# A change to a kernel

A Trainium2 kernel in raw Bass. Each change is traced through the code before it is run; then its result is given, and at the end why.

## The inputs

From the reference program:

~~~python
D_MODEL = 1024
BATCH = 1
SEQ = 2048
DEPTH = 1
DEC_BATCH = 8
DEC_SEQ = 4
PAST_LEN = 1024
PAGE_SIZE = 128
HEAD_DIM = 64
HEADS_PER_GROUP = 4
WINDOWS = (128, 512, 2048)
DILATIONS = (1, 4, 16)
N_HEADS = HEADS_PER_GROUP * len(WINDOWS)
ATTN_W = N_HEADS * HEAD_DIM
ATTN_OUT_W = HEADS_PER_GROUP * HEAD_DIM
BLOCK = 128
POOL_WINDOWS = (2, 4, 8, 16)
POOL_GROUPS = len(POOL_WINDOWS)
POOL_GW = 128
POOL_W = POOL_GROUPS * POOL_GW
POOL_STATE = max(POOL_WINDOWS) - 1
N_EXPERT_GROUPS = 4
EXPERTS_PER_GROUP = 8
N_EXPERTS = N_EXPERT_GROUPS * EXPERTS_PER_GROUP
TOP_K = 2
D_EXPERT = 512
MOE_BLOCK = 128
IN_W = 3 * ATTN_W + POOL_W + 2 * D_MODEL
NEG = -1e30
EPS = 1e-6
kernel_name = "hybrid_dilated_pool_hmoe_step"
_drawn_inputs = setup_inputs
def setup_inputs(seed: int = 0) -> dict:
    key = jax.random.key(seed)
    ks = iter(jax.random.split(key, 32))
    def nrm(shape, scale=1.0):
        return jax.random.normal(next(ks), shape, jnp.float32) * scale
    inp = {}
    inp['x_prompt'] = nrm((BATCH, SEQ, D_MODEL))
    inp['x_sample'] = nrm((DEC_BATCH, DEC_SEQ, D_MODEL))
    for w in WINDOWS:
        lb = min(w, PAST_LEN)
        inp['cache_k_w%d' % w] = nrm((DEC_BATCH, lb, HEADS_PER_GROUP, HEAD_DIM))
        inp['cache_v_w%d' % w] = nrm((DEC_BATCH, lb, HEADS_PER_GROUP, HEAD_DIM))
    inp['state_pool'] = nrm((DEC_BATCH, POOL_STATE, POOL_W))
    inp['ln1'] = 1.0 + nrm((D_MODEL,), 0.02)
    inp['w_in'] = nrm((D_MODEL, IN_W), D_MODEL ** -0.5)
    inp['q_gain'] = 1.0 + nrm((N_HEADS, HEAD_DIM), 0.02)
    inp['k_gain'] = 1.0 + nrm((N_HEADS, HEAD_DIM), 0.02)
    inp['pool_lin'] = nrm((POOL_GROUPS, POOL_GW, POOL_GW), POOL_GW ** -0.5)
    inp['pool_scale'] = 1.0 + nrm((POOL_W,), 0.02)
    inp['w_pa'] = nrm((ATTN_OUT_W, D_MODEL), ATTN_OUT_W ** -0.5)
    inp['w_pb'] = nrm((POOL_W, D_MODEL), POOL_W ** -0.5)
    inp['w_o'] = nrm((D_MODEL, D_MODEL), D_MODEL ** -0.5)
    inp['ln2'] = 1.0 + nrm((D_MODEL,), 0.02)
    inp['w_rg'] = nrm((D_MODEL, N_EXPERT_GROUPS), D_MODEL ** -0.5)
    inp['b_rg'] = nrm((N_EXPERT_GROUPS,), 0.01)
    inp['w_re'] = nrm((D_MODEL, N_EXPERTS), D_MODEL ** -0.5)
    inp['b_re'] = nrm((N_EXPERTS,), 0.01)
    inp['w_gate'] = nrm((N_EXPERTS, D_MODEL, D_EXPERT), D_MODEL ** -0.5)
    inp['w_up'] = nrm((N_EXPERTS, D_MODEL, D_EXPERT), D_MODEL ** -0.5)
    inp['w_down'] = nrm((N_EXPERTS, D_EXPERT, D_MODEL), D_EXPERT ** -0.5)
    return inp
def setup_inputs(seed=0):
    import zlib
    import numpy as np
    out = dict(_drawn_inputs(seed))
    spreads = {}
    factors = {'q_gain': 6.253,
     'k_gain': 2.842,
     'pool_scale': 3.072,
     'b_rg': 17.379,
     'ln2': 3.197,
     'b_re': 8.0}
    for name, (base, spread) in spreads.items():
        noise = np.random.default_rng([zlib.crc32(name.encode()), seed]).standard_normal(out[name].shape)
        drawn = base * np.exp(spread * noise) if base else spread * noise
        out[name] = __import__('jax').numpy.asarray(drawn.astype(out[name].dtype))
    for name, factor in factors.items():
        out[name] = (out[name] * factor).astype(out[name].dtype)
    return out
~~~

## The kernel

This version passes the check below. Parts that the changes do not touch are left out, as marked.

~~~python
from contextlib import ExitStack
import concourse.bass as bass
from concourse import mybir
F32 = mybir.dt.float32
F32R = mybir.dt.float32r
I32 = mybir.dt.int32
U32 = mybir.dt.uint32
ACT = mybir.ActivationFunctionType
ALU = mybir.AluOpType
AX = mybir.AxisListType
P = 128
D = 1024
KC = D // P
SEQ, DEC_B, DEC_S = 2048, 8, 4
NS = DEC_B * DEC_S
TILES = SEQ // P + 1
ROWS = TILES * P
HD, HG = 64, 4
GW = HG * HD
NG = 3
AW = NG * GW
# ... lines 22 to 37 left out
def by_twos(eng, n, body, peeled=1):
    for t in range(2 * peeled):
        body(t, t % 2, t // 2)
    if n // 2 > peeled:
        with eng.Fori(peeled, n // 2) as j:
# ... lines 43 to 46 left out
def rows(t):
    return bass.ds(t * P, P)
def wait_apart(eng, sem, count, done):
    if not isinstance(count, int) or count > 0:
        eng.wait_ge(*done)
        eng.wait_ge(sem, count)
# ... lines 53 to 59 left out
    def sem(self, name):
        self.sems.append(self.ctx.enter_context(self.nc.semaphore(f"{self.stage}_{name}")))
        return self.sems[-1]
# ... lines 63 to 70 left out
def norm_and_turn(nc, x, ln1, ident_in, xT):
    with ExitStack() as ctx:
# ... lines 73 to 87 left out
        squared = m.sem("squared")
        rooted = m.sem("rooted")
        inverted = m.sem("inverted")
        normed = m.sem("normed")
        turns = m.sem("turns")
        hi_done = m.sem("hi_done")
        lo_done = m.sem("lo_done")
        stored = [m.pool_sem(f"stored{s}") for s in range(2)]
        block = m.block()
        @block.sync
        def _(sp):
            sp.dma_start(lnrow[:, :], ln1[None, :].partition_broadcast(P)).then_inc(consts_in, 16)
            sp.dma_start(ident[:, :], ident_in).then_inc(consts_in, 16)
            def load(t, s, k):
                if not (isinstance(t, int) and t < 2):
                    sp.wait_ge(normed, t - 1)
                sp.dma_start(xin[:, s, :], x[rows(t), :]).then_inc(x_in[s], 16)
            by_twos(sp, TILES, load)
        @block.gpsimd
        def _(pool):
            pool.memset(eps[:, :], EPS).then_inc(eps_set, 1)
            def store(t, s, k):
                pool.wait_ge(lo_done, t + 1)
                pool.dma_start(xT[t].rearrange("p a c n -> p a (c n)"), split[:, s, :, :].bitcast(F32)).then_inc(stored[s], 16)
            by_twos(pool, TILES, store)
            pool.wait_ge(stored[0], 16 * (TILES - TILES // 2))
            pool.wait_ge(stored[1], 16 * (TILES // 2))
        @block.scalar
        def _(act):
            act.wait_ge(eps_set, 1)
            def root(t, s, k):
                act.wait_ge(x_in[s], 16 * k + 16)
                if not (isinstance(t, int) and t < 2):
                    act.wait_ge(normed, t - 1)
                act.activation(junk[:, :], xin[:, s, :], ACT.Square, accum_out=ss[:, s:s + 1]).then_inc(squared, 1)
                act.wait_ge(squared, t + 1)
                act.activation(rms[:, s:s + 1], ss[:, s:s + 1], ACT.Sqrt, bias=eps[:, 0:1],
                               scale=1.0 / D).then_inc(rooted, 1)
            def step(t, s, k):
                if not (isinstance(t, int) and t == TILES - 1):
                    root(t + 1, 1 - s, k + s)
                act.wait_ge(turns, t + 1)
                if not (isinstance(t, int) and t < 2):
                    act.wait_ge(stored[s], 16 * k)
                act.activation(split[:, s, 0, :].rearrange("p (b n) -> p b n", b=2), turned[:, s, :, :],
                               ACT.Copy).then_inc(hi_done, 1)
            root(0, 0, 0)
            by_twos(act, TILES, step)
        @block.vector
        def _(dve):
            dve.wait_ge(consts_in, 32)
            def norm(t, s):
                dve.wait_ge(rooted, t + 1)
                dve.reciprocal(rstd[:, s:s + 1], rms[:, s:s + 1]).then_inc(inverted, 1)
                dve.wait_ge(inverted, t + 1)
                if not (isinstance(t, int) and t < 2):
                    dve.wait_ge(turns, t - 1)
                dve.scalar_tensor_tensor(xn[:, s, :], xin[:, s, :], rstd[:, s:s + 1], lnrow[:, :],
                                         ALU.mult, ALU.mult).then_inc(normed, 1)
            def step(t, s, k):
                if not (isinstance(t, int) and t == TILES - 1):
                    norm(t + 1, 1 - s)
                dve.wait_ge(hi_done, t + 1)
                dve.tensor_tensor(split[:, s, 1, :].rearrange("p (b n) -> p b n", b=2), turned[:, s, :, :],
                                  split[:, s, 0, :].bitcast(F32).rearrange("p (b n) -> p b n", b=2),
                                  ALU.subtract).then_inc(lo_done, 1)
            norm(0, 0)
            by_twos(dve, TILES, step)
        @block.tensor
        def _(pe):
            pe.wait_ge(consts_in, 32)
            def step(t, s, k):
                pe.wait_ge(normed, t + 1)
                if not (isinstance(t, int) and t < 2):
                    pe.wait_ge(lo_done, t - 1)
                for c in range(KC):
                    last = pe.transpose(turned[:, s, c // 4, (c % 4) * P:(c % 4 + 1) * P],
                                        xn[:, s, c * P:(c + 1) * P], ident[:, :])
                last.then_inc(turns, 1)
            by_twos(pe, TILES, step)
# ... lines 168 to 174 stand in the diff
        w_raw = m.sb("w_raw", [P, KC, D])
        w_hi = [m.sb(f"w_hi{i}", [P, KC, D], F32R) for i in range(2)]
        w_lo = [m.sb(f"w_lo{i}", [P, KC, D], F32R) for i in range(2)]
        xs = m.sb("xs", [P, 2, 2, KC, P], F32R)
        out = m.sb("out", [P, 2, D])
        sq = m.sb("sq", [P, AW])
        gain = m.sb("gain", [P, 2, AW])
        eps = m.sb("eps", [P, 1])
        ss = m.sb("ss", [P, heads])
        rms = m.sb("rms", [P, heads])
        rstd = m.sb("rstd", [P, heads])
        acc = m.ps("acc", [P, 2, 2, 512])
        consts_in = m.sem("consts_in")
        eps_set = m.sem("eps_set")
        w_first = [m.pool_sem(f"w_first{c}") for c in range(KC)]
        w_loaded = m.pool_sem("w_loaded")
        w_hi_done = m.sem("w_hi_done")
        w_lo_done = m.sem("w_lo_done")
        x_loaded = [m.sem(f"x_loaded{s}") for s in range(2)]
        copied = m.sem("copied")
        products = m.sem("products")
        squared = m.sem("squared")
        summed = m.sem("summed")
        rooted = m.sem("rooted")
        inverted = m.sem("inverted")
        scaled = m.sem("scaled")
        left_psum = m.sem("left_psum")
        ready = m.sem("ready")
        stored = [m.pool_sem(f"stored{s}") for s in range(2)]
# ... lines 204 to 221 stand in the diff
                by_twos(sp, TILES, load)
            sp.wait_ge(copied, 16 * (TILES - 1) * len(groups))
        @block.gpsimd
        def _(pool):
            pool.memset(eps[:, :], EPS).then_inc(eps_set, 1)
            def load_w(g):
                _, col, nb = groups[g]
                for c in range(KC):
                    if g:
                        pool.wait_ge(w_lo_done, KC * (g - 1) + c + 1)
                    pool.dma_start(w_raw[:, c, 0:2 * nb], w_in[c * P:(c + 1) * P, col:col + 2 * nb]).then_inc(w_loaded if g else w_first[c], 16)
            load_w(0)
            for g in range(len(groups)):
# ... lines 235 to 248 stand in the diff
                w, cs = width(g), bass.ds(c, 1)
                act.activation(w_hi[g % 2][:, cs, 0:w], w_raw[:, cs, 0:w], ACT.Copy).then_inc(w_hi_done, 1)
            act.wait_ge(eps_set, 1)
            for c in range(KC):
                act.wait_ge(w_first[c], 16)
                split_w(0, c)
# ... lines 255 to 269 stand in the diff
                        split_w(g + 1, k)
                by_twos(act, TILES, tile)
        @block.vector
        def _(dve):
            def split_w(g, c):
                w, cs = width(g), bass.ds(c, 1)
                dve.wait_ge(w_hi_done, c + (KC * g + 1))
                dve.tensor_tensor(w_lo[g % 2][:, cs, 0:w], w_raw[:, cs, 0:w], w_hi[g % 2][:, cs, 0:w].bitcast(F32),
                                  ALU.subtract).then_inc(w_lo_done, 1)
            dve.wait_ge(consts_in, 32)
            for c in range(KC):
                split_w(0, c)
# ... lines 282 to 300 stand in the diff
                    by_twos(dve, TILES, tile)
                elif g + 1 < len(groups):
                    for c in range(KC):
                        split_w(g + 1, c)
        @block.tensor
        def _(pe):
            for g, (name, _, nb) in enumerate(groups):
                hi, lo = w_hi[g % 2], w_lo[g % 2]
# ... lines 309 to 323 stand in the diff
def wait(eng, sem, count):
    if not isinstance(count, int) or count > 0:
        eng.wait_ge(sem, count)
def by_fours(eng, n, body, peel_last=False):
    for s in range(4):
        body(s, s, 0)
    with eng.Fori(1, n // 4 - peel_last) as j:
        for s in range(4):
            body(j * 4 + s, s, j)
    if peel_last:
        for s in range(4):
            body(n - 4 + s, s, n // 4 - 1)
def prompt_attention(nc, z, att, ident_in, bias_in):
    NB = SEQ // P
    steps = NB * NG
    with ExitStack() as ctx:
        m = Memory(nc, ctx, "attn")
        ident = m.sb("ident", [P, P])
        bias = m.sb("bias", [P, NG + 1, HG, 2 * P])
        bias1 = m.sb("bias1", [P, HG, 2 * P])
        q = m.sb("q", [P, 4, GW])
        k = m.sb("k", [P, 4, 2, GW])
        v = m.sb("v", [P, 4, 2, GW])
        qkT = m.sb("qkT", [P, 2, 6, P])
        sc = m.sb("sc", [P, 2, HG, 2 * P])
        pr = m.sb("pr", [P, 2, HG, 2 * P])
        prT = m.sb("prT", [P, 2, HG, 2, P])
        nmax = m.sb("nmax", [P, 4, HG])
        out = m.sb("out", [P, 4, HG, HD + 2])
        ps_turn = m.ps("turn", [P, 2, 512])
        ps_sc = m.ps("sc_ps", [P, HG, 2 * P])
        ps_prT = m.ps("prT_ps", [P, HG, 2, P])
        ps_o = m.ps("o_ps", [P, 2, 512])
        consts_in = m.sem("consts_in")
        qk_in = [m.sem(f"qk_in{s}") for s in range(4)]
        v_in = [m.sem(f"v_in{s}") for s in range(4)]
        qk_turned = m.sem("qk_turned")
        qk_copied = m.sem("qk_copied")
        scored = m.sem("scored")
        biased = m.sem("biased")
        maxed = m.sem("maxed")
        negated = m.sem("negated")
        exped = m.sem("exped")
        p_turned = m.sem("p_turned")
        p_copied_act = m.sem("p_copied_act")
        p_copied_dve = m.sem("p_copied_dve")
        weighted = m.sem("weighted")
        o_copied = m.sem("o_copied")
        stored = [m.pool_sem(f"stored{s}") for s in range(4)]
        block = m.block()
        def nk(g):
            return 1 if g == 2 else 2
        def view(name, g):
            a = z[name][:, g * GW:(g + 1) * GW]
            return a.rearrange("(l r) c -> r l c", r=DIL[g])
        def place(g, i):
            if DIL[g] == NB:
                return i, 0, 0
            if g == 0:
                return 0, i * P, (max(i - 1, 0) * P if isinstance(i, int) else (i - 1) * P)
            if isinstance(i, int):
                return i % DIL[g], i // DIL[g] * P, max(i // DIL[g] - 1, 0) * P
            return i[1], i[0] * P, (i[0] - 1) * P
        def all_blocks(eng, body):
            for g in range(NG):
                def one(t, s, j, g=g):
                    i = t if isinstance(t, int) or g != 1 else (j, s)
                    body(g, g * NB + t, s, g * (NB // 4) + j, i)
                by_fours(eng, NB, one, peel_last=(g == NG - 1))
        @block.sync
        def _(sp):
            sp.dma_start(ident[:, :], ident_in).then_inc(consts_in, 16)
            sp.dma_start(bias[:, :, :, :], bias_in[0:NG + 1].rearrange("g p h k -> p g h k")).then_inc(consts_in, 16)
            sp.dma_start(bias1[:, :, :], bias_in[NG + 1]).then_inc(consts_in, 16)
            def load(g, n, s, j, i):
                r, own, former = place(g, i)
                wait(sp, qk_turned, n - 3)
                wait_apart(sp, weighted, n - 3, (consts_in, 48))
                qv, kv, vv = view("q", g), view("k", g), view("v", g)
                sp.dma_start(q[:, s, :], qv[r, bass.ds(own, P), :]).then_inc(qk_in[s], 16)
# ... lines 404 to 409 left out
        def _(pool):
            def store(g, n, s, j, i):
# ... lines 412 to 414 left out
                pool.dma_start(dst[r, bass.ds(own, P), :], out[:, s, :, :].rearrange("p h e -> p (h e)")).then_inc(stored[s], 16)
            all_blocks(pool, store)
            for s in range(4):
                pool.wait_ge(stored[s], 16 * steps // 4)
        @block.tensor
        def _(pe):
# ... lines 421 to 456 left out
            def step(g, n, s, j, i):
                first = isinstance(i, int) and i < 2
                gb = g - 1 if first else g
                sb_, jb = (s + 2) % 4, (j if s >= 2 else j - 1)
                if not (isinstance(n, int) and n < 2):
                    turn_p(gb, n - 2, sb_)
                scores(g, n, s)
                sn, jn = (s + 1) % 4, (j if s < 3 else j + 1)
                if not (isinstance(n, int) and n == steps - 1):
                    turn_qk(g, n + 1, sn, jn)
                if not (isinstance(n, int) and n < 2):
                    weigh_v(gb, n - 2, sb_, jb)
# ... lines 469 to 473 left out
        def _(dve):
# ... lines 475 to 483 left out
            def step(g, n, s, j, i):
                gb = g - 1 if isinstance(i, int) and i < 2 else g
                if not (isinstance(n, int) and n < 2):
                    copy_p(gb, n - 2, (s + 2) % 4)
                b = 2 - nk(g)
                table = bias[:, g, :, b * P:2 * P]
                if g == 0 and isinstance(i, int) and i == 0:
                    table = bias[:, NG, :, :]
                if g == 1 and isinstance(i, int) and i < DIL[1]:
# ... lines 493 to 495 left out
                dve.scalar_tensor_tensor(sc[:, s % 2, :, b * P:2 * P], ps_sc[:, :, b * P:2 * P], HD ** -0.5,
                                         table, ALU.mult, ALU.add).then_inc(biased, 1)
                dve.wait_ge(biased, n + 1)
                wait(dve, stored[s], 16 * j)
# ... lines 500 to 502 left out
                dve.tensor_scalar(nmax[:, s, :], out[:, s, :, HD], -1.0, None, ALU.mult).then_inc(negated, 1)
                if not (isinstance(n, int) and n < 2):
# ... lines 505 to 510 left out
        def _(act):
            def copy_p(g, n, s):
# ... lines 513 to 515 left out
                act.activation(prT[:, s % 2, 0:2, b:2, :], ps_prT[:, 0:2, b:2, :], ACT.Copy).then_inc(p_copied_act, 1)
            def copy_qk(n, s):
                act.wait_ge(qk_turned, n + 1)
                wait(act, scored, n - 1)
                act.activation(qkT[:, s % 2, :, :].rearrange("p (a x) n -> p a (x n)", a=2), ps_turn[:, :, 0:3 * P],
                               ACT.Copy).then_inc(qk_copied, 1)
            copy_qk(0, 0)
            def step(g, n, s, j, i):
                gb = g - 1 if isinstance(i, int) and i < 2 else g
                if not (isinstance(n, int) and n < 2):
                    copy_p(gb, n - 2, (s + 2) % 4)
                if not (isinstance(n, int) and n == steps - 1):
# ... lines 528 to 536 left out
def sample_and_pooling(nc, z, att, caches_kv, joined, sbias_in, state, pool_lin, pool_scale, ident_in, inv_count_in, poolT):
# ... lines 538 to 541 left out
    with ExitStack() as ctx:
# ... lines 543 to 602 left out
        def _(sp):
# ... lines 604 to 609 left out
            def load(t, s, j):
                wait(sp, turned, t - 3)
                sp.dma_start(u[:, s, :], z["u"][rows(t), :]).then_inc(u_in[s], 16)
# ... lines 613 to 673 left out
        def _(act):
# ... lines 675 to 679 left out
            def copy(t, s, k):
                act.wait_ge(turned, t + 1)
                act.activation(uT[:, :, bass.ds(t * P + PAD, P)], ps_turn[:, s, :, :], ACT.Copy).then_inc(copied, 1)
# ... lines 683 to 688 left out
            for g in range(PG):
                last = act.activation(ext[:, g, :, PSTATE:EXT], ps_turn[:, 0, g, 0:NS].rearrange("p (b s) -> p b s", b=DEC_B), ACT.Copy)
            last.then_inc(copied, 1)
            act.wait_ge(turned, TILES + 1)
            for g in range(PG):
                last = act.activation(ext[:, g, :, 0:PSTATE], ps_turn[:, 1, g, 0:DEC_B * PSTATE].rearrange("p (b t) -> p b t", b=DEC_B), ACT.Copy)
# ... lines 695 to 697 left out
            def next_hi():
                nonlocal n_jobs
                for n in range(n_jobs, min(n_jobs + 2, len(jobs))):
# ... lines 701 to 705 left out
                    act.activation(res_hi[:, n % 2, 0:b - a], ps_lin[:, n % 2, 0:b - a], ACT.Copy, scale=scale[:, g:g + 1]).then_inc(hi_done, 1)
# ... lines 707 to 720 left out
        def _(dve):
            n_jobs = 0
            def next_lo():
                nonlocal n_jobs
                for n in range(n_jobs, min(n_jobs + 2, len(jobs))):
# ... lines 726 to 729 left out
                    dve.scalar_tensor_tensor(res_lo[:, n % 2, 0:b - a], ps_lin[:, n % 2, 0:b - a], scale[:, g:g + 1],
                                             res_hi[:, n % 2, 0:b - a].bitcast(F32), ALU.mult, ALU.subtract).then_inc(lo_done, 1)
                n_jobs = min(n_jobs + 2, len(jobs))
            def products(o):
# ... lines 734 to 736 left out
            def scores(o):
                g, n, pr = products(o)
                dve.wait_ge(k_in, seen[g])
                dve.tensor_tensor(pr, keys[:, 0:n, :], q[:, g, :][:, None, :].broadcast_to([P, n, HD]), ALU.mult).then_inc(k_read, 1)
# ... lines 741 to 744 left out
                dve.scalar_tensor_tensor(sc[:, 0:n], sc[:, 0:n], HD ** -0.5, sbias[:, g, 0:n], ALU.mult, ALU.add).then_inc(steps, 1)
# ... lines 746 to 748 left out
                dve.tensor_scalar(nmax[:, :], att_out[:, g, HD:HD + 1], -1.0, None, ALU.mult).then_inc(negated, 1)
            def weigh(o):
                g, n, pr = products(o)
                dve.wait_ge(v_in, seen[g])
                dve.wait_ge(exped, o + 1)
                dve.tensor_tensor(pr, values[:, 0:n, :], ex[:, 0:n, None].broadcast_to([P, n, HD]), ALU.mult).then_inc(v_read, 1)
# ... lines 755 to 769 left out
            def means(g):
# ... lines 771 to 782 left out
                own_step(dve.tensor_tensor(head[:, g, :], src[:, PAD:2 * PAD], inv[:, g, :], ALU.mult))
                own_step(dve.scalar_tensor_tensor(zT[:, g, 0:SEQ], src[:, PAD:W], 1.0 / w, uT[:, g, PAD:W], ALU.mult, ALU.subtract))
                own_step(dve.scalar_tensor_tensor(zT[:, g, SEQ:SEQ + NS].rearrange("p (b s) -> p b s", b=DEC_B), esrc[:, :, PSTATE:EXT], 1.0 / w,
                                                  ext[:, g, :, PSTATE:EXT], ALU.mult, ALU.subtract))
# ... lines 787 to 798 left out
def merge_and_route(nc, x, z, att, poolT, w_pa, w_pb, w_o, ln2, w_rg, b_rg, w_re, b_re, ident_in, h_out, xn_out, logits_out):
    NL = EG + NE
    with ExitStack() as ctx:
# ... lines 802 to 841 left out
        x_loaded = [m.sem(f"x_loaded{s}") for s in range(2)]
# ... lines 843 to 863 left out
        normed = m.sem("normed")
# ... lines 865 to 872 left out
        def there(t):
            return not isinstance(t, int) or 0 <= t < TILES
        w_rows = [(w_pa, c) for c in range(KA)] + [(w_pb, c) for c in range(KP)] + [(w_o, c) for c in range(KC)]
        @block.sync
        def _(sp):
# ... lines 878 to 886 left out
            def load(t, s, k):
                wait_apart(sp, a_mixed, t - 1, (consts_in, 96))
                sp.dma_start(a_in[:, s].rearrange("p g h e -> p g (h e)"), att[:, rows(t), :].rearrange("g p e -> p g e")).then_inc(a_loaded[s], 16)
# ... lines 890 to 892 left out
                sp.dma_start(gates[:, 0, :], z["ga"][rows(t), :]).then_inc(g_loaded, 16)
                sp.dma_start(gates[:, 1, :], z["gb"][rows(t), :]).then_inc(g_loaded, 16)
                wait_apart(sp, normed, t - 1, (consts_in, 96))
                if not (isinstance(t, int) and t < 2):
                    wait_apart(sp, h_stored[s], 16 * k, (consts_in, 96))
                sp.dma_start(xh[:, s, :], x[rows(t), :]).then_inc(x_loaded[s], 16)
            by_twos(sp, TILES, load)
        @block.gpsimd
        def _(pool):
            pool.memset(eps[:, :], EPS).then_inc(eps_set, 1)
            def store(t, s, k):
                wait_apart(pool, h_done, t + 1, (eps_set, 1))
                pool.dma_start(h_out[rows(t), :], xh[:, s, :]).then_inc(h_stored[s], 16)
                wait_apart(pool, normed, t + 1, (eps_set, 1))
                pool.dma_start(xn_out[rows(t), :], xn[:, :]).then_inc(n_stored, 16)
                wait_apart(pool, l_done, t + 1, (eps_set, 1))
                pool.dma_start(logits_out[rows(t), :], logits[:, s, :]).then_inc(l_stored, 16)
# ... lines 910 to 915 left out
        def _(pe):
# ... lines 917 to 931 left out
            def step(t, s, k):
# ... lines 933 to 951 left out
                if there(t - 2):
                    pe.wait_ge(normed, t - 1)
# ... lines 954 to 965 left out
        def _(act):
            act.wait_ge(eps_set, 1)
            for i in range(KW):
                act.wait_ge(w_in_sem[i % 2], 16 * (i // 2 + 1))
                act.activation(w_hi[:, i, :], w_raw[:, i % 2, :], ACT.Copy).then_inc(w_hi_done, 1)
# ... lines 971 to 980 left out
            def step(t, s, k):
                if there(t - 1):
                    act.wait_ge(m_turned, t)
                    wait(act, o_product, t - 1)
                    act.activation(mT[:, 0, :, :].rearrange("p (b c) n -> p b (c n)", b=2), ps_turn[:, :, :], ACT.Copy).then_inc(m_hi, 1)
                if there(t):
                    act.wait_ge(a_turned, t + 1)
                    wait(act, a_product, t)
                    act.activation(aT[:, 0, :, :].rearrange("p c n -> p (c n)"), ps_turn[:, 0, 0:GW], ACT.Copy).then_inc(a_hi, 1)
                if there(t) and there(t + 1):
                    weigh(t + 1)
                if there(t - 2):
                    act.wait_ge(n_turned, t - 1)
                    wait(act, l_product, t - 2)
                    act.activation(xnT[:, :, :].rearrange("p (b c) n -> p b (c n)", b=2), ps_turn[:, :, :], ACT.Copy).then_inc(n_copied, 1)
# ... lines 996 to 1001 left out
        def _(dve):
# ... lines 1003 to 1006 left out
            def combine(t, s, k):
# ... lines 1008 to 1014 left out
                dve.tensor_tensor(a[:, :, :, HD + 1], a[:, :, :, HD + 1], wt[:, :, :], ALU.mult).then_inc(own, 1)
# ... lines 1016 to 1020 left out
                dve.tensor_tensor(wt[:, :, :], wt[:, :, :], den[:, None, :].broadcast_to([P, NG, HG]), ALU.mult).then_inc(own, 1)
                dve.wait_ge(own, 5 * t + 4)
                for g in range(NG):
                    last = dve.tensor_tensor(a[:, g, :, 0:HD], a[:, g, :, 0:HD], wt[:, g, :, None].broadcast_to([P, HG, HD]), ALU.mult)
# ... lines 1025 to 1036 left out
            def step(t, s, k):
# ... lines 1038 to 1041 left out
                if there(t):
                    dve.wait_ge(g_loaded, 32 * (t + 1))
                    dve.wait_ge(p_product, t + 1)
                    dve.tensor_tensor(halves(gates[:, 1, :]), halves(gates[:, 1, :]), ps_p[:, :, :], ALU.mult).then_inc(gated, 1)
# ... lines 1046 to 1048 left out
                if there(t):
                    dve.wait_ge(a_product, t + 1)
                    dve.tensor_tensor(halves(gates[:, 0, :]), halves(gates[:, 0, :]), ps_a[:, :, :], ALU.mult).then_inc(gated, 1)
# ... lines 1052 to 1054 left out
                if there(t - 1):
                    dve.wait_ge(o_product, t)
                    dve.wait_ge(x_loaded[1 - s], 16 * (k + s))
# ... lines 1058 to 1062 left out
                if there(t - 1):
# ... lines 1064 to 1068 left out
                    dve.scalar_tensor_tensor(xn[:, :], xh[:, 1 - s, :], rstd[:, 0:1], lnrow[:, :], ALU.mult, ALU.mult).then_inc(normed, 1)
# ... lines 1070 to 1072 left out
def routing(nc, logits_in, a, slots, weight_out, counts_out, over_out, pairs):
    PADT, PADE = 16, 16
    with ExitStack() as ctx:
# ... lines 1076 to 1078 left out
        before = m.sb("before", [P, P])
# ... lines 1080 to 1122 left out
        stored = m.sem("stored")
        block = m.block()
        @block.sync
        def _(sp):
            for dst, src in ((lg[:, :, :], logits_in.rearrange("(t p) n -> p t n", p=P)), (ones[:, :], a["ones"]),
                             (before[:, :], a["before"]), (real[:, :], a["real"]), (first_g[:, :], a["first_group"]),
# ... lines 1129 to 1131 left out
            sp.dma_start(weight_out.rearrange("(t p) k -> p t k", p=P), weight[:, :, :], allow_slow_non_contiguous=True).then_inc(stored, 16)
            sp.dma_start(over_out, owner_i[0:1, :]).then_inc(stored, 16)
            sp.dma_start(counts_out, total_i[0:1, :, :].rearrange("p a e -> p (a e)")).then_inc(stored, 16)
            sp.wait_ge(stored, 48)
# ... lines 1136 to 1162 left out
        def _(pe):
            pe.wait_ge(loaded, 144)
            pe.wait_ge(chosen, 1)
            for i, (a0, b0) in enumerate(((0, HALF), (HALF, TILES))):
# ... lines 1167 to 1169 left out
                last = pe.matmul(ps_rank[:, i, 0:w], before[:, :], flat, start=True, stop=True)
            last.then_inc(counted, 1)
        @block.vector
        def _(dve):
# ... lines 1174 to 1183 left out
            def pick_first(out, values, best, order, n, scratch):
                then(dve.tensor_tensor(out, values, over(best, n), ALU.is_equal))
                then(dve.tensor_tensor(out, out, table(order, n), ALU.mult))
# ... lines 1187 to 1194 left out
            then(dve.tensor_scalar(g4[2][:, :, :], g4[0][:, :, :], 1.0, 1e30, ALU.subtract, ALU.mult))
            for g in range(EG):
                here = slice(g * EPG, (g + 1) * EPG)
                then(dve.tensor_tensor(el[:, :, here], lg[:, :, EG + g * EPG:EG + (g + 1) * EPG], over(g4[0][:, :, g], EPG), ALU.mult))
# ... lines 1199 to 1201 left out
            then(dve.scalar_tensor_tensor(tmp[:, :, :], e1[:, :, :], -3e38, el[:, :, :], ALU.mult, ALU.add))
# ... lines 1203 to 1205 left out
            then(dve.tensor_tensor(e1[:, :, :], e1[:, :, :], over(real[:, :], NE), ALU.mult))
            then(dve.tensor_tensor(e2[:, :, :], e2[:, :, :], over(real[:, :], NE), ALU.mult))
# ... lines 1208 to 1210 left out
            then(dve.scalar_tensor_tensor(t1[6][:, :], t1[5][:, :], 1.0, t1[4][:, :], ALU.add, ALU.mult))
            then(dve.reciprocal(weight[:, :, 0], t1[6][:, :]))
            then(dve.tensor_tensor(weight[:, :, 1], weight[:, :, 0], t1[5][:, :], ALU.mult))
# ... lines 1214 to 1247 left out
            then(dve.tensor_scalar(start[:, :], start[:, :], float(P), float((NE - 1) * 2 * P), ALU.mult, ALU.add))
            then(dve.tensor_tensor(start[:, :], start[:, :], base[:, :], ALU.subtract))
            then(dve.tensor_tensor(beyond[:, :, :], beyond[:, :, :], table(start[:, :], NE), ALU.mult))
            then(dve.tensor_tensor(where[:, :, :], where[:, :, :], beyond[:, :, :], ALU.add))
            for k, e in enumerate((e1, e2)):
                then(dve.tensor_tensor(tmp[:, :, :], where[:, :, :], e[:, :, :], ALU.mult))
# ... lines 1254 to 1261 left out
def experts(nc, xn, slots, counts_in, w_gate, w_up, w_down, ident_in, y_tok):
    U = 12
    with ExitStack() as ctx:
# ... lines 1265 to 1287 left out
        class Kind:
            def __init__(self, f, number):
                self.number = number
                self.xg = m.sb(f"xg_{f}", [P, D])
                self.xT = m.sb(f"xT_{f}", [P, 2, KC, P], F32R)
# ... lines 1293 to 1308 left out
                self.stored = m.pool_sem(f"stored_{f}")
# ... lines 1310 to 1312 left out
        def loop(eng, body):
            body(0, 0, 0)
            body(1, 1, 0)
            with eng.Fori(1, NE // 2 - 1) as j:
# ... lines 1317 to 1320 left out
        def x_blocks(eng, e):
            return eng.value_load(counts[0:1, bass.ds(e + NE, 1)], min_val=1, max_val=NE)
        def is_last(e):
            return isinstance(e, int) and e == NE - 1
        def if_x(eng, e, do, otherwise):
            count = eng.value_load(counts[0:1, bass.ds(e, 1)], min_val=0, max_val=SEQ + NS)
            with eng.If(count > P):
                do()
            with eng.Else():
                otherwise()
        def x_then_m(eng, run_x, skip_x, run_m):
            def one(e, s, k):
                if_x(eng, e, lambda: run_x(e), lambda: skip_x(e))
                run_m(e)
            loop(eng, one)
# ... lines 1336 to 1352 left out
        def _(pool):
# ... lines 1354 to 1363 left out
            def scatter(B, e, s):
                pool.wait_ge(B.y_copied, e + 1)
                pool.sem_inc(passed, 1)
                pool.indirect_dma_start(out=y_tok, out_offset=bass.IndirectOffsetOnAxis(ap=rows_out[:, s, B.number:B.number + 1], axis=0),
                                        in_=B.y[:, :], in_offset=None).then_inc(B.stored, 16)
            def step(e, s, k):
# ... lines 1370 to 1380 left out
                wait(pool, M.stored, 16 * e)
                pick(rows_out, e, s, 1, e * 2 + 3 - is_last(e))
                pool.sem_inc(passed, 1)
                with pool.If(this_has_x):
                    scatter(X, e, s)
                    pool.wait_ge(X.stored, 16 * x_blocks(pool, e))
# ... lines 1387 to 1395 left out
            pool.wait_ge(M.stored, 16 * NE)
# ... lines 1397 to 1404 left out
        def _(pe):
# ... lines 1406 to 1411 left out
            def gate_up(B, e, i):
                half = i // 4
                wait(pe, w_lo, U * e + i + 1)
                for c in (2 * (i % 4), 2 * (i % 4) + 1):
                    for n, (part, w) in enumerate(((0, gu_hi), (0, gu_lo), (1, gu_hi))):
                        last = pe.matmul(ps_gu[:, half, :, :].rearrange("p a n -> p (a n)"), B.xT[:, part, c, :],
# ... lines 1418 to 1470 left out
        def _(act):
            def split_hi(e, i):
# ... lines 1473 to 1475 left out
                act.activation(hi, raw, ACT.Copy).then_inc(w_hi, 1)
            def x_hi(B, e):
                act.wait_ge(B.x_turned, e + 1)
                wait(act, B.used, U * (e - 1) + 8)
                act.activation(B.xT[:, 0].rearrange("p (b c) n -> p b (c n)", b=2), ps_turn[:, :, :], ACT.Copy).then_inc(B.x_hi, 1)
            def sigmoid(B, e, half):
                act.wait_ge(B.used, U * e + 4 * half + 4)
                wait(act, B.hidden, 2 * e - 1 + half)
                act.activation(B.sig[:, half, :], ps_gu[:, half, 0, :], ACT.Sigmoid).then_inc(B.sigged, 1)
            def h_hi(B, e, half):
                act.wait_ge(B.h_turned, 2 * e + half + 1)
                wait(act, B.used, U * e)
                act.activation(B.hT[:, 0, 2 * half:2 * half + 2, :].rearrange("p c n -> p (c n)"), ps_h[:, half, 0:2 * P],
                               ACT.Copy).then_inc(B.h_hi, 1)
            def store_y(B, e):
# ... lines 1491 to 1493 left out
                else:
                    wait(act, M.stored, 16 * e)
                act.activation(B.y[:, :].rearrange("p (b n) -> p b n", b=2), ps_y[:, :, :], ACT.Copy).then_inc(B.y_copied, 1)
# ... lines 1497 to 1538 left out
        def _(dve):
# ... lines 1540 to 1543 left out
            def x_lo(B, e):
                dve.wait_ge(B.x_hi, e + 1)
                dve.tensor_tensor(B.xT[:, 1].rearrange("p (b c) n -> p b (c n)", b=2), ps_turn[:, :, :],
                                  B.xT[:, 0].bitcast(F32).rearrange("p (b c) n -> p b (c n)", b=2), ALU.subtract).then_inc(B.x_lo, 1)
            def hidden(B, e, half):
                dve.wait_ge(B.sigged, 2 * e + half + 1)
                wait(dve, B.h_turned, 2 * e - 1 + half)
                dve.tensor_tensor(B.hid[:, half, :], B.sig[:, half, :], ps_gu[:, half, 0, :], ALU.mult).then_inc(B.gated, 1)
                dve.wait_ge(B.gated, 2 * e + half + 1)
                dve.tensor_tensor(B.hid[:, half, :], B.hid[:, half, :], ps_gu[:, half, 1, :], ALU.mult).then_inc(B.hidden, 1)
# ... lines 1554 to 1597 left out
def expert_overflow(nc, xn, slots, over_in, w_gate, w_up, w_down, ident_in, y_tok):
    with ExitStack() as ctx:
# ... lines 1600 to 1630 left out
        stored = m.pool_sem("stored")
        block = m.block()
        def each(eng, body):
            eng.wait_ge(consts_in, 32)
            n = eng.value_load(over[0:1, 0:1], min_val=0, max_val=OVER)
            with eng.If(n > 0):
                with eng.Fori(0, OVER) as j:
                    body(j)
            with eng.Else():
                eng.wait_ge(consts_in, 32)
# ... lines 1641 to 1651 left out
        def _(pool):
# ... lines 1653 to 1656 left out
            with pool.If(n > 0):
                with pool.Fori(0, OVER // 2) as k:
                    for half in range(2):
# ... lines 1660 to 1666 left out
                        pool.indirect_dma_start(out=y_tok, out_offset=bass.IndirectOffsetOnAxis(ap=idx[:, half, 1:2], axis=0),
                                                in_=y[:, :], in_offset=None).then_inc(stored, 16)
                        pool.wait_ge(stored, 16 * j + 16)
# ... lines 1670 to 1696 left out
        def _(act):
            act.sem_inc(fresh, 1)
            def step(j):
                act.wait_ge(x_turned, j + 1)
                act.activation(xgT[:, :, :].rearrange("p (b c) n -> p b (c n)", b=2), ps_turn[:, :, :], ACT.Copy).then_inc(x_copied, 1)
                act.wait_ge(gu_done, j + 1)
                act.activation(hid[:, 0, :], ps_gu[:, 0, :], ACT.Sigmoid).then_inc(sigged, 1)
                act.wait_ge(h_turned, j + 1)
                act.activation(hidT[:, :, :].rearrange("p c n -> p (c n)"), ps_turn[:, 0, :], ACT.Copy).then_inc(h_copied, 1)
                act.wait_ge(y_done, j + 1)
                act.activation(y[:, :].rearrange("p (b n) -> p b n", b=2), ps_y[:, :, :], ACT.Copy).then_inc(y_copied, 1)
                act.wait_ge(stored, 16 * j + 16)
# ... lines 1709 to 1711 left out
        def _(dve):
            def step(j):
                dve.wait_ge(sigged, j + 1)
                dve.tensor_tensor(hid[:, 1, :], hid[:, 0, :], ps_gu[:, 0, :], ALU.mult).then_inc(gated, 1)
                dve.wait_ge(gated, j + 1)
                dve.tensor_tensor(hid[:, 1, :], hid[:, 1, :], ps_gu[:, 1, :], ALU.mult).then_inc(hidden, 1)
            each(dve, step)
def add_results(nc, h, y_tok, weight_in, y_prompt, y_sample):
    with ExitStack() as ctx:
        m = Memory(nc, ctx, "final")
        SLOTS = 3
# ... lines 1723 to 1730 left out
        stored = [m.sem(f"stored{s}") for s in range(SLOTS)]
# ... lines 1732 to 1745 left out
        def _(dve):
            dve.wait_ge(loaded, 16)
            for t in range(TILES):
                s, n = t % SLOTS, n_rows(t)
                dve.wait_ge(tile_in[s], 48 * (t // SLOTS + 1))
                wait(dve, stored[s], 16 * (t // SLOTS))
                dve.scalar_tensor_tensor(out[0:n, s, :], ys[0:n, s, 0, :], weight[0:n, t, 0:1], ht[0:n, s, :], ALU.mult, ALU.add).then_inc(one, 1)
                dve.wait_ge(one, t + 1)
                dve.scalar_tensor_tensor(out[0:n, s, :], ys[0:n, s, 1, :], weight[0:n, t, 1:2], out[0:n, s, :], ALU.mult, ALU.add).then_inc(two, 1)
        @block.scalar
        def _(act):
            for t in range(TILES):
                s = t % SLOTS
                act.wait_ge(two, t + 1)
                if t < TILES - 1:
                    act.dma_start(y_prompt[t * P:(t + 1) * P, :], out[:, s, :]).then_inc(stored[s], 16)
                else:
                    act.dma_start(y_sample, out[0:NS, s, :]).then_inc(stored[s], 16)
            for s in range(SLOTS):
                act.wait_ge(stored[s], 16 * ((TILES + SLOTS - 1 - s) // SLOTS))
# ... lines 1766 to 1787 left out
def build(nc, a, outs):
    def dram(name, shape, dt=F32):
        return nc.dram_tensor(name, shape, dt).ap()
    xT = dram("xT", [TILES, P, 2, KC, P])
    z = {n: dram("z_" + n, [ROWS, w]) for n, w in (("q", AW), ("k", AW), ("v", AW), ("u", PW), ("ga", D), ("gb", D))}
# ... lines 1793 to 1804 left out
    norm_and_turn(nc, a["x"], a["ln1"], a["ident"], xT)
    project(nc, xT, a["w_in"], a["q_gain"], a["k_gain"], z, kept_rows(a, outs))
# ... lines 1807 to 1815 left out
def constants(np):
# ... lines 1817 to 1839 left out
    return {
        "ident": np.eye(P, dtype=np.float32),
        "ones": np.ones((P, P), np.float32),
        "before": (np.arange(P)[:, None] < np.arange(P)[None, :]).astype(np.float32),
# ... lines 1844 to 1880 left out
~~~

## The check

Each version is built for the chip and then run in the instruction-level simulator with its race detector on. The run must end, and the outputs must be finite and agree with the reference within bounds. A version can fail by a data race, a semaphore race, a deadlock, NaN or inf, wrong values, a read of memory that it has not written, or a refusal by the build. The simulator fills memory that was never written with NaN and refuses most reads of bytes that still belong to an earlier tile. The race detector takes semaphore waits and drains, with what follows from them, as order. Queue order serves between TensorE's matmuls and transposes, except in the row-tile case below; on another engine it does not order a compute instruction's write after an earlier compute instruction's read, whatever the distance. It also counts as data races, when nothing orders them, two engines on one PSUM bank and 32-partition quadrant, reads included; two matmuls from different row tiles of one tiling mode into one bank and quadrant; and two Pool instructions in which different Q7 cores both read or both write the same 16 partitions, the cores being counted from each operand's start partition. A wait on an engine's compute instruction covers its earlier compute instructions. Most reads of SBUF or PSUM bytes last written under another tensor's name are refused, padding included.

## Change 1, to the kernel above

~~~diff
--- before.py
+++ after.py
@@ -168,7 +168,6 @@
 def project(nc, xT, w_in, q_gain, k_gain, z, kept):
     groups = [("q", 0, 384), ("k", AW, 384), ("v", 2 * AW, 384), ("u", 3 * AW, 256),
               ("ga", 3 * AW + PW, 512), ("gb", 3 * AW + PW + D, 512)]
-    n_slot = (TILES - TILES // 2, TILES // 2)
     heads = AW // HD
     with ExitStack() as ctx:
         m = Memory(nc, ctx, "proj")
@@ -204,18 +203,17 @@
         block = m.block()
         def width(g):
             return 2 * groups[g][2]
+        def seat(g, s, k):
+            return (g * TILES + s) % 2, k + (g * TILES + s) // 2
         @block.sync
         def _(sp):
             sp.dma_start(gain[:, 0, :], q_gain.rearrange("h d -> (h d)")[None, :].partition_broadcast(P)).then_inc(consts_in, 16)
             sp.dma_start(gain[:, 1, :], k_gain.rearrange("h d -> (h d)")[None, :].partition_broadcast(P)).then_inc(consts_in, 16)
             for g in range(len(groups)):
                 def load(t, s, k, g=g):
-                    before = g * TILES + t
-                    if not (isinstance(t, int) and t < 2):
-                        sp.wait_ge(products, before - 1)
-                    elif g and t < 2:
-                        sp.wait_ge(products, g * TILES)
-                    sp.dma_start(xs[:, s, :, :, :].bitcast(F32), xT[t]).then_inc(x_loaded[s], 16)
+                    q, _ = seat(g, s, k)
+                    wait(sp, products, t + (g * TILES - 1))
+                    sp.dma_start(xs[:, q, :, :, :].bitcast(F32), xT[t]).then_inc(x_loaded[q], 16)
                     if not (isinstance(t, int) and t == TILES - 1):
                         dst, src = kept[g]
                         sp.dma_start(dst[bass.ds(k, 1), s], src[bass.ds(k, 1), s]).then_inc(copied, 16)
@@ -235,14 +233,14 @@
                 if g + 1 < len(groups):
                     load_w(g + 1)
                 def store(t, s, k, g=g):
+                    q, _ = seat(g, s, k)
                     pool.wait_ge(ready, g * TILES + t + 1)
-                    pool.dma_start(z[groups[g][0]][rows(t), :], out[:, s, 0:width(g)]).then_inc(stored[s], 16)
+                    pool.dma_start(z[groups[g][0]][rows(t), :], out[:, q, 0:width(g)]).then_inc(stored[q], 16)
                 by_twos(pool, TILES, store)
             for s in range(2):
-                pool.wait_ge(stored[s], 16 * n_slot[s] * len(groups))
-        def slot_free(eng, g, t, s, k):
-            if not (isinstance(t, int) and t < 2 and g == 0):
-                eng.wait_ge(stored[s], 16 * (g * n_slot[s] + k))
+                pool.wait_ge(stored[s], 16 * (TILES * len(groups) + 1 - s) // 2)
+        def slot_free(eng, q, before):
+            wait(eng, stored[q], 16 * before)
         @block.scalar
         def _(act):
             def split_w(g, c):
@@ -255,15 +253,16 @@
             for g, (name, _, nb) in enumerate(groups):
                 def tile(t, s, k, g=g, name=name, nb=nb):
                     n = g * TILES + t
+                    q, before = seat(g, s, k)
                     act.wait_ge(products, n + 1)
                     if name in "qk":
-                        act.activation(sq[:, :].rearrange("p (b n) -> p b n", b=2), acc[:, s, :, 0:nb],
+                        act.activation(sq[:, :].rearrange("p (b n) -> p b n", b=2), acc[:, q, :, 0:nb],
                                        ACT.Square).then_inc(squared, 1)
                         act.wait_ge(summed, n + 1)
                         act.activation(rms[:, :], ss[:, :], ACT.Sqrt, bias=eps[:, 0:1], scale=1.0 / HD).then_inc(rooted, 1)
                     else:
-                        slot_free(act, g, t, s, k)
-                        act.activation(out[:, s, 0:2 * nb].rearrange("p (b n) -> p b n", b=2), acc[:, s, :, 0:nb],
+                        slot_free(act, q, before)
+                        act.activation(out[:, q, 0:2 * nb].rearrange("p (b n) -> p b n", b=2), acc[:, q, :, 0:nb],
                                        ACT.Sigmoid if name in ("ga", "gb") else ACT.Copy).then_inc(ready, 1)
                     if s == 1 and g + 1 < len(groups):
                         act.wait_ge(w_loaded, 16 * KC * (g + 1))
@@ -282,19 +281,20 @@
             for g, (name, _, nb) in enumerate(groups):
                 def tile(t, s, k, g=g, nb=nb):
                     n = g * TILES + t
+                    q, before = seat(g, s, k)
                     dve.wait_ge(squared, n + 1)
                     dve.tensor_reduce(ss[:, :], sq[:, :].rearrange("p (h d) -> p h d", d=HD), AX.X, ALU.add).then_inc(summed, 1)
                     dve.wait_ge(rooted, n + 1)
                     dve.reciprocal(rstd[:, :], rms[:, :]).then_inc(inverted, 1)
                     dve.wait_ge(inverted, n + 1)
-                    slot_free(dve, g, t, s, k)
+                    slot_free(dve, q, before)
                     for b in range(2):
                         r = rstd[:, b * 6:(b + 1) * 6][:, :, None].broadcast_to([P, 6, HD])
-                        last = dve.tensor_tensor(out[:, s, b * nb:(b + 1) * nb].rearrange("p (h d) -> p h d", d=HD),
-                                                 acc[:, s, b, 0:nb].rearrange("p (h d) -> p h d", d=HD), r, ALU.mult)
+                        last = dve.tensor_tensor(out[:, q, b * nb:(b + 1) * nb].rearrange("p (h d) -> p h d", d=HD),
+                                                 acc[:, q, b, 0:nb].rearrange("p (h d) -> p h d", d=HD), r, ALU.mult)
                     last.then_inc(scaled, 1)
                     dve.wait_ge(scaled, n + 1)
-                    dve.tensor_tensor(out[:, s, 0:AW], out[:, s, 0:AW], gain[:, g, :], ALU.mult).then_inc(ready, 1)
+                    dve.tensor_tensor(out[:, q, 0:AW], out[:, q, 0:AW], gain[:, g, :], ALU.mult).then_inc(ready, 1)
                     if s == 1:
                         split_w(g + 1, k)
                 if name in "qk":
@@ -309,15 +309,13 @@
                 pe.wait_ge(w_lo_done, KC * (g + 1))
                 def tile(t, s, k, g=g, nb=nb, hi=hi, lo=lo):
                     n = g * TILES + t
-                    pe.wait_ge(x_loaded[s], 16 * (g * n_slot[s] + k) + 16)
-                    if not (isinstance(t, int) and t < 2):
-                        pe.wait_ge(ready, n - 1)
-                    elif g:
-                        pe.wait_ge(ready, g * TILES)
+                    q, before = seat(g, s, k)
+                    pe.wait_ge(x_loaded[q], 16 * before + 16)
+                    wait(pe, ready, n - 1)
                     for c in range(KC):
                         for i, (xp, w) in enumerate(((0, hi), (0, lo), (1, hi))):
                             for b in range(2):
-                                last = pe.matmul(acc[:, s, b, 0:nb], xs[:, s, xp, c, :], w[:, c, b * nb:(b + 1) * nb],
+                                last = pe.matmul(acc[:, q, b, 0:nb], xs[:, q, xp, c, :], w[:, c, b * nb:(b + 1) * nb],
                                                  start=(c == 0 and i == 0), stop=(c == KC - 1 and i == 2))
                     last.then_inc(products, 1)
                 by_twos(pe, TILES, tile)
~~~

### Trace

1. The diff, in order.
- `n_slot` is removed. `seat(g, s, k)` is added and returns a slot and a count of earlier uses.
- SP load: `xs` slot `q`, `x_loaded[q]`, and a single `products` wait in place of two branches.
- Pool: the store reads `out[:, q]` and increments `stored[q]`. The final `stored` waits are rewritten, and `slot_free` takes `(eng, q, before)`.
- ACT and DVE tiles: `acc` and `out` are indexed by `q`.
- PE tile: `x_loaded[q]`, `wait(pe, ready, n - 1)`, and `acc`/`xs` by `q`. The branch `elif g: pe.wait_ge(ready, g * TILES)` is gone.

2. `seat`. TILES is 17 and there are 6 groups. With t = 2k + s, n = 17g + 2k + s, so `(g * TILES + s) % 2` is n % 2 and `k + (g * TILES + s) // 2` is n // 2.
- n = 0 gives (0, 0). n = 17 (g=1, s=0, k=0) gives (1, 8). n = 33 (g=1, s=0, k=8) gives (1, 16). n = 34 gives (0, 17). n = 101 gives (1, 50).
- Slots alternate across group boundaries, and the parity is static even when k is a loop value. The arithmetic is right.

3. SP load. Could it overwrite `xs` while PE reads it? `wait(sp, products, t + (g * TILES - 1))` waits for n - 1, meaning tiles 0 to n-2 are finished.
- For n = 0 and 1 the counts are -1 and 0, and the helper skips them. For n = 17 it waits for 16, so tile 15, the last user of slot 1, is done.
- `x_loaded[q]` has one tile load in flight per slot: `products` reaching n-1 implies that PE already met the wait for tile n-2.
- PE waits for `16 * before + 16`, which for n = 17 is 144. Slot 1 had 8 loads (n = 1 to 15) and this is the ninth. The line agrees.

4. Slot release for `out`. `wait(eng, stored[q], 16 * before)` for n = 34 asks `stored[0]` for 272, which is the 17 stores of n = 0 to 32. The count is exact, so overwriting `out` follows the store that read that slot, provided that each store started at the right moment. That depends on `ready`.

5. Final Pool wait: `16 * (TILES * len(groups) + 1 - s) // 2`. Python multiplies before it divides.
- s = 0: 16 × 103 = 1648, and 1648 // 2 = 824.
- s = 1: 16 × 102 = 1632, and 1632 // 2 = 816.
- Each slot receives 51 stores of 16, so both semaphores end at 816. `stored[0]` never reaches 824, and no printed line adds the missing 8.
- Pool therefore stops at the end of this stage on every schedule that gets there.

6. Same-group `acc` reuse on PE. `wait(pe, ready, n - 1)` means n-1 increments have arrived, intended as tiles 0 to n-2. Within q and k, only DVE increments `ready` (`gain[:, g, :]` … `.then_inc(ready, 1)`), in tile order. Within v, u, ga and gb, only ACT does. Inside one such run the count names a tile.
- The boundary q to k (n = 17) stays with DVE, so it also holds.

7. The boundary k to v changes the incrementing engine from DVE (n = 33) to ACT (n = 34). The removed `elif g: pe.wait_ge(ready, g * TILES)` held PE tile 34 until `ready` was 34, meaning DVE had finished tile 33. What holds it now?
- PE tile 34 waits for `ready` ≥ 33, which covers tiles 0 to 32 only.
- It also waits for `w_lo_done` ≥ 24. Those increments come from `split_w(2, k)` at s == 1 in group 1, the last at t = 15 (n = 32), before DVE tile 33.
- It waits for `x_loaded[0]` too, whose load needs `products` ≥ 33.
- None of these follows DVE's `ready` for tile 33.

8. Does ACT wait for DVE's tile 33 elsewhere? ACT tile 33 ends with Sqrt incrementing `rooted`; DVE then still has the reciprocal, two multiplies and the gain multiply. ACT tile 34 waits for `products` ≥ 35 (PE tile 34) and `stored[0]` ≥ 272 (the store of tile 32, which needs `ready` ≥ 33), then increments `ready`. No wait reaches DVE's last instruction of tile 33. The engines are independent and synchronise only through semaphores, as the Trainium skill's architecture overview states, so the two increments of `ready` are unordered.

9. Who waits on the ambiguous value? Pool's store of tile 33 waits for `ready` ≥ 34, and PE tile 35 waits for `ready` ≥ 34 before writing `acc[:, 1]`. Either ACT's increment (34) or DVE's (33) can bring the count from 33 to 34. If ACT's arrives first, Pool stores unfinished `out[:, 1]` and PE overwrites PSUM banks that DVE still reads. One wait can be met by different increments.
- PE tile 34 takes 48 matmuls, so DVE probably finishes earlier in time, but timing is not an order.

10. Weight buffers. `split_w(g + 1, 0)` on ACT comes after `products` for t = 1 of group g, which covers all of group g-1's matmuls on that buffer. DVE's `w_lo` follows `w_hi_done`. Both hold. Group changes after v stay on ACT, so `ready` has one writer there.

11. Weighing. Two faults stand. The unordered `ready` increments arise at tile 34 of 102, and the missing order is present on every schedule, so a detector working by order finds it whichever increment arrives first. The 824 wait is certain too, but is met only after all 102 tiles. The forecast is a semaphore race on `ready` at the k-to-v boundary, with the Pool hang on `stored[0]` as the alternative if the race is not reported as the run reaches it.

Verdict before the run: it fails with a semaphore race (chance of passing: 2 in 100).

### Result

The version failed with a semaphore race.

~~~text
SemaphoreRace: Activation (I-1125) increments semaphore 136:proj_ready from 34 to 35 and is not ordered after Pool (I-815)'s wait for it >= 34, which can be met by DVE (I-1479) (incremented it to 34) and also by this update: on hardware the wait may pass after either.
~~~

## Why change 1 failed

Another version passed the same check. Against the failing version:

~~~diff
--- before.py
+++ after.py
@@ -198,13 +198,19 @@
         inverted = m.sem("inverted")
         scaled = m.sem("scaled")
         left_psum = m.sem("left_psum")
-        ready = m.sem("ready")
+        normed = m.sem("normed")
+        copied_out = m.sem("copied_out")
         stored = [m.pool_sem(f"stored{s}") for s in range(2)]
         block = m.block()
         def width(g):
             return 2 * groups[g][2]
         def seat(g, s, k):
             return (g * TILES + s) % 2, k + (g * TILES + s) // 2
+        def wait_output(eng, g, t):
+            if g < 2:
+                wait(eng, normed, t + (g * TILES + 1))
+            else:
+                wait(eng, copied_out, t + ((g - 2) * TILES + 1))
         @block.sync
         def _(sp):
             sp.dma_start(gain[:, 0, :], q_gain.rearrange("h d -> (h d)")[None, :].partition_broadcast(P)).then_inc(consts_in, 16)
@@ -234,11 +240,11 @@
                     load_w(g + 1)
                 def store(t, s, k, g=g):
                     q, _ = seat(g, s, k)
-                    pool.wait_ge(ready, g * TILES + t + 1)
+                    wait_output(pool, g, t)
                     pool.dma_start(z[groups[g][0]][rows(t), :], out[:, q, 0:width(g)]).then_inc(stored[q], 16)
                 by_twos(pool, TILES, store)
             for s in range(2):
-                pool.wait_ge(stored[s], 16 * (TILES * len(groups) + 1 - s) // 2)
+                pool.wait_ge(stored[s], 16 * ((TILES * len(groups) + 1 - s) // 2))
         def slot_free(eng, q, before):
             wait(eng, stored[q], 16 * before)
         @block.scalar
@@ -263,7 +269,7 @@
                     else:
                         slot_free(act, q, before)
                         act.activation(out[:, q, 0:2 * nb].rearrange("p (b n) -> p b n", b=2), acc[:, q, :, 0:nb],
-                                       ACT.Sigmoid if name in ("ga", "gb") else ACT.Copy).then_inc(ready, 1)
+                                       ACT.Sigmoid if name in ("ga", "gb") else ACT.Copy).then_inc(copied_out, 1)
                     if s == 1 and g + 1 < len(groups):
                         act.wait_ge(w_loaded, 16 * KC * (g + 1))
                         split_w(g + 1, k)
@@ -294,7 +300,7 @@
                                                  acc[:, q, b, 0:nb].rearrange("p (h d) -> p h d", d=HD), r, ALU.mult)
                     last.then_inc(scaled, 1)
                     dve.wait_ge(scaled, n + 1)
-                    dve.tensor_tensor(out[:, q, 0:AW], out[:, q, 0:AW], gain[:, g, :], ALU.mult).then_inc(ready, 1)
+                    dve.tensor_tensor(out[:, q, 0:AW], out[:, q, 0:AW], gain[:, g, :], ALU.mult).then_inc(normed, 1)
                     if s == 1:
                         split_w(g + 1, k)
                 if name in "qk":
@@ -311,7 +317,10 @@
                     n = g * TILES + t
                     q, before = seat(g, s, k)
                     pe.wait_ge(x_loaded[q], 16 * before + 16)
-                    wait(pe, ready, n - 1)
+                    if not (isinstance(t, int) and t < 2):
+                        wait_output(pe, g, t - 2)
+                    elif g:
+                        wait_output(pe, g - 1, TILES + t - 2)
                     for c in range(KC):
                         for i, (xp, w) in enumerate(((0, hi), (0, lo), (1, hi))):
                             for b in range(2):
~~~

`ready` has two incrementers: DVE's gain multiply for q and k (34 tiles), then ACT's Copy or Sigmoid into `out` from v on. As its last store of group k, Pool stores tile 33 on `ready` >= 34. In the failing version PE tile 34's only wait on `ready` is `wait(pe, ready, n - 1)`, for 33; its waits on `x_loaded[0]` and `w_lo_done` do not reach DVE's tile 33 either. ACT's tile 34 waits for `products` and, through `slot_free`, `stored[0]` >= 272, the store of tile 32. Nothing orders DVE's last increment before ACT's first, so either can bring the count to 34. The rule is the message's: a wait that different unordered updates can meet.

The passing kernel had `elif g: pe.wait_ge(ready, g * TILES)`, 34 before tile 34. Its slot rule also made ACT wait for `stored[0]` >= 16 * 18 = 288, which includes tile 33's store. The change removed the first and, by giving tile 33 to slot 1, lost the second.

The repair gives DVE `normed` and ACT `copied_out`, and `wait_output` picks the one that owns the tile. That is a cure: no count has two writers.

A chip could be harmed: engines synchronise only through semaphores, so Pool could store an unfinished `out` and PE could overwrite `acc` (not run). The 824 wait would also hang it (not run).

The trace in hindsight. The forecast was right. Steps 7 to 9 decided it: PE's wait of 33 against the removed 34, `stored[0]` >= 272 reaching only tile 32, and the wait of 34 that both engines can meet. The message names exactly that Pool wait and the ACT and DVE increments.

Recounted: 51 stores per slot give 816, while 16 * 103 // 2 is 824, so step 5's hang on `stored[0]` is real in the code but no run reached it. The passing version lacks it: the added parentheses give 16 * 51 = 816.

The result settles that this detector reports the unordered increments although DVE probably finishes first; it settles nothing about the hang. All of `project` is printed, but the end of `by_twos` (lines 43 to 46) is not: the steps that place tile 16 of a group at s = 0, k = 8 take that from unseen lines, and the counts agree with it.

To carry over. When a change renumbers buffer slots or shortens waits at a phase boundary, check each counting semaphore whose incrementing engine changes there: some remaining wait must order the new engine's first increment after the old engine's last, or after each wait that does not count it. When a count is rewritten, evaluate `*` and `//` in Python's left-to-right order.
